# A change to a kernel

A Trainium2 kernel in raw Bass. Each change is traced through the code before it is run; then its result is given, and at the end why.

## The inputs

From the reference program:

~~~python
D_MODEL = 1024
BATCH = 1
SEQ = 1024
DEPTH = 1
GRID_W = 64
CTX_LEN = 256
MLA_HEADS = 8
QK_NOPE = 128
QK_ROPE = 64
V_DIM = 128
Q_LORA = 384
KV_LORA = 256
ROPE_BASE = 10000.0
ROPE_PAIRS = QK_ROPE // 4
Q_BLOCK = 128
ATTN_SCALE = (QK_NOPE + QK_ROPE) ** -0.5
MLA_WIDTH = MLA_HEADS * V_DIM
ML_HEADS = 4
ML_INNER = 1024
ML_HEAD_DIM = ML_INNER // ML_HEADS
QKV_BLOCK = 4
QKV_NBLK = ML_INNER // QKV_BLOCK
CONV_W = 5
CHUNK = 128
N_EXPERTS = 16
EXPERT_FF = 1024
CAP_FACTOR = 2
EPS = 1e-6
IN_SIZES = (Q_LORA, KV_LORA, QK_ROPE, ML_INNER, ML_INNER, D_MODEL, D_MODEL)
IN_DIM = Q_LORA + KV_LORA + QK_ROPE + 2 * ML_INNER + 2 * D_MODEL
DEPTH_2 = 2
D_MIX = D_MODEL
W_F = D_MIX // 4
W_ATT = D_MIX // 4
W_CONV = D_MIX // 4
W_POOL = D_MIX // 4
HEAD_DIM = 64
N_HEADS = W_ATT // HEAD_DIM
N_KV_HEADS = N_HEADS // 2
GQA = N_HEADS // N_KV_HEADS
KV_DIM = N_KV_HEADS * HEAD_DIM
ATT_SCALE = HEAD_DIM ** -0.5
ROPE_FREQS = HEAD_DIM // 4
ROPE_THETA = 10000.0
F_HEADS = 4
def setup_inputs(seed=0):
    out = dict(first_inputs(seed))
    for name, value in second_inputs(seed + 1).items():
        if name != "x":
            out[name + "_2"] = value
    return out
def setup_inputs(seed=0):
    import zlib
    import numpy as np
    out = dict(_drawn_inputs(seed))
    spreads = {}
    factors = {'ctx': 5.923,
     'c_ctx': 4.805,
     'b_mod': 3.984,
     'norm1': 8.0,
     'q_norm': 8.0,
     'w_uq': 4.228,
     'kv_norm': 8.0,
     'conv_b': 8.0,
     'ml_norm': 8.0,
     'ml_skip': 8.0,
     'norm2': 8.0,
     'final_norm': 2.93,
     'ctx_2': 8.0,
     'c_ctx_2': 6.458,
     'b_mod_2': 2.769,
     'q_gain_2': 23.506,
     'k_gain_2': 23.594,
     'conv_b_2': 42.648,
     'pool_scale_2': 10.571}
    for name, (base, spread) in spreads.items():
        noise = np.random.default_rng([zlib.crc32(name.encode()), seed]).standard_normal(out[name].shape)
        drawn = base * np.exp(spread * noise) if base else spread * noise
        out[name] = __import__('jax').numpy.asarray(drawn.astype(out[name].dtype))
    for name, factor in factors.items():
        out[name] = (out[name] * factor).astype(out[name].dtype)
    return out
~~~

## The kernel

This version passes the check below. Parts that the changes do not touch are left out, as marked.

~~~python
from contextlib import ExitStack
import numpy as np
import concourse.bass as bass
from concourse import mybir
F32 = mybir.dt.float32
FR = mybir.dt.float32r
I32 = mybir.dt.int32
U32 = mybir.dt.uint32
ALU = mybir.AluOpType
ACT = mybir.ActivationFunctionType
AX = mybir.AxisListType
ds = bass.ds
P = 128
BANK = 512
D = 1024
KD = D // P
# ... lines 17 to 34 left out
PA_NORM1, PA_QN, PA_KVN, PA_CB, PA_MLN, PA_SKIP, PA_CW, PA_BM = 0, 8, 11, 13, 21, 29, 37, 77
# ... lines 36 to 39 left out
T_Q, T_K, T_V, T_ZA, T_UF, T_ZF, T_B, T_C, T_H, T_ZC, T_UP, T_ZP = 0, 2, 3, 4, 6, 8, 10, 12, 14, 16, 18, 20
def tables():
    f = np.float32
    out = {"ident": np.eye(P, dtype=f), "rev": np.ascontiguousarray(np.eye(P, dtype=f)[::-1])}
# ... lines 44 to 61 left out
    for n, name in ((N_LAT, "lat"), (N_CTX, "ctx")):
# ... lines 63 to 65 left out
        norm = 1.0 / np.sqrt(n * 64.0)
        small = np.zeros((2, P, P))
        for b in (0, 64):
            small[0, b:b + 64, b:b + 64] = np.cos(2 * np.pi * d / 64) * norm
            small[1, b:b + 64, b:b + 64] = -np.sin(2 * np.pi * d / 64) * norm
# ... lines 71 to 82 left out
class Phase(ExitStack):
    def __init__(self, nc, tag, to=None):
        super().__init__()
        self.nc, self.tag, self.sems, self.to = nc, tag, [], to
    def sb(self, name, shape, dt=F32, side=None):
        return self.enter_context(self.nc.sbuf_tensor(f"{self.tag}_{name}", shape, dt, side=side))
    def ps(self, name, shape, dt=F32):
# ... lines 90 to 101 left out
class Steps:
    def __init__(self, eng, sem):
        self.eng, self.sem, self.n, self.base = eng, sem, 0, 0
# ... lines 105 to 111 left out
        mm = nc.tensor.matmul(out, lhsT, rhs, start=n == 0, stop=n == last)
# ... lines 113 to 128 left out
        mm = nc.tensor.matmul(out[:, c, :], xh[:, k], wl[:, k, cols], start=False, stop=k == KD - 1)
# ... lines 130 to 134 left out
def modulation(nc, g):
    io = g.io
    NB = 4
    with Phase(nc, "mod") as ph:
# ... lines 139 to 150 left out
        x = g.scratch[:, 0:NT * D].rearrange("p (t n) -> p t n", n=D)
        tp = ph.ps("tp", [P, 2, BANK])
        acc = ph.ps("acc", [P, BANK])
        row = ph.ps("row", [P, 2, BANK])
        ps = ph.ps("ps", [P, 2, BANK])
        pw = ph.ps("pw", [P, BANK])
        names = ("ident_in", "c_in", "par_in", "c_turned", "par_t", "par_c", "zero", "act_c", "dve_c", "row_full", "row_copied",
                 "mod_full", "gate_in", "built", "turned", "copied", "folded", "scaled", "stored", "rest_in", "picked",
                 "squared", "var_done", "root_done", "inv_done")
        (ident_in, c_in, par_in, c_turned, par_t, par_c, zero, act_c, dve_c, row_full, row_copied, mod_full, gate_in, built,
         turned, copied, folded, scaled, stored, rest_in, picked, squared, var_done, root_done, inv_done) = (
# ... lines 162 to 169 left out
        with nc.Block(no_gpsimd_drain=True) as block:
# ... lines 171 to 178 left out
            def _(sp):
# ... lines 180 to 188 left out
                sp.dma_start(g.ident[:], io["t_ident"]).then_inc(ident_in, 16)
# ... lines 190 to 210 left out
            def _(pe):
# ... lines 212 to 216 left out
                def columns(j):
                    pe.wait_ge(row_copied, j + 1)
                    for n in range(4):
                        at = 4 * j + n
                        mm = pe.transpose(acc[:, 2 * at:2 * at + 2], mrow[:, at * P:(at + 1) * P], g.ident[0:2, 0:2])
# ... lines 222 to 224 left out
                pe.transpose(tp[:, 0, 0:32], craw[:], g.ident[0:32, 0:32]).then_inc(c_turned, 1)
# ... lines 226 to 228 left out
                for side in range(2):
                    pe.transpose(tp[:, 1, side * P:(side + 1) * P], raw[:, side, :], g.ident[:]).then_inc(par_t, 1)
# ... lines 231 to 233 left out
                for n in range(6):
                    if n >= 2:
                        pe.wait_ge(copied, n - 1)
                    for k in range(4):
                        q, t = divmod(4 * n + k, KD)
                        mm = pe.transpose(ps[:, n % 2, k * P:(k + 1) * P], bd[:, q, t, :], g.ident[:])
                    mm.then_inc(turned, 1)
# ... lines 241 to 253 left out
            def _(act):
# ... lines 255 to 266 left out
                for l in range(2):
                    for half in (0, HD):
                        for at, gain in ((PB_QG, io["q_gain_2"]), (PB_KG, io["k_gain_2"])):
                            act.dma_start(raw[at + l:at + l + 1, 1, half:half + HD], gain[l:l + 1, :]).then_inc(par_in, 16)
# ... lines 271 to 275 left out
            def _(dve):
# ... lines 277 to 293 left out
                for side, dst in enumerate((g.pa, g.pb)):
# ... lines 295 to 305 left out
                for n in range(6):
                    dve.wait_ge(turned, n + 1)
                    dve.tensor_copy(bdt[:].rearrange("p q t n -> p (q t n)")[:, n * BANK:(n + 1) * BANK],
                                    ps[:, n % 2, :]).then_inc(copied, 1)
# ... lines 310 to 314 left out
                dve.tensor_copy(g.wg2[:].rearrange("p t n -> p (t n)"), pw[:, 0:32 * KD])
                scale_rows(2)
                row_out(3)
                scale_rows(3)
                dve.wait_ge(par_c, 2)
                dve.wait_ge(mod_full, 1)
                av = acc[:, 0:32].rearrange("p (n s) -> p n s", s=2)
                for s in range(2):
                    dve.tensor_tensor(g.mod1[:, s, :], av[:, :, s], g.pa[:, PA_BM:PA_BM + 16], ALU.add)
                scale_rows(4)
ROWS_FREE = 6
class TurnedRows:
    def __init__(self, nc, g, ph, segments, norm, mod, at_shift, at_scale, scratch, tp, loads):
        self.nc, self.g, self.norm, self.mod, self.at_shift, self.at_scale, self.tp = nc, g, norm, mod, at_shift, at_scale, tp
        self.tiles = [(s, col + t * P) for _, pairs, s, col in segments for t in range(2 * pairs)]
        self.rows_of = [src[t * P:(t + 1) * P, :] for src, pairs, _, _ in segments for t in range(2 * pairs)]
        self.x = scratch[:, 0:NT * D].rearrange("p (t n) -> p t n", n=D)
# ... lines 332 to 339 stand in the diff
            for n, src in enumerate(self.rows_of):
                sp.wait_ge(self.g.xn_stored[n % 2], 16 * (n // 2 + 1))
                if n == ROWS_FREE:
                    for j in range(2):
                        sp.wait_ge(self.g.xb_stored[j], 16 * self.g.n_xb[j])
                sp.dma_start(self.x[:, n, :], src).then_inc(self.x_in[n], 16)
        also(sp)
    def scalar(self, act, also):
        if self.x_in:
            for j in range(2):
                act.wait_ge(self.g.xn_stored[j], 8 * NT)
                act.wait_ge(self.g.xb_stored[j], 16 * self.g.n_xb[j])
        act.wait_ge(self.gain_done, 2)
        for n, (s, col) in enumerate(self.tiles):
# ... lines 354 to 360 stand in the diff
            act.wait_ge(self.out_a, n + 1)
            act.wait_ge(self.out_b, n + 1)
            act.activation(self.g.hT[:, :, col:col + P], self.y[:, n % 2], ACT.Copy).then_inc(self.high_done, 1)
            also(n)
    def gpsimd(self, pool):
        for n, (_, col) in enumerate(self.tiles):
            pool.wait_ge(self.high_done, n + 1)
            pool.tensor_tensor(self.g.hT_low[:, :, col:col + P], self.y[:, n % 2], self.g.hT[:, :, col:col + P].bitcast(F32),
                               ALU.subtract).then_inc(self.low_done, 1)
    def vector(self, dve, also):
        if self.x_in:
            for j in range(2):
                dve.wait_ge(self.g.xn_stored[j], 8 * NT)
                dve.wait_ge(self.g.xb_stored[j], 16 * self.g.n_xb[j])
        for s in range(2):
            dve.scalar_tensor_tensor(self.gain[:, s, :], self.mod[:, s, self.at_scale:self.at_scale + KD], 1.0, self.norm,
# ... lines 377 to 389 stand in the diff
        for n in range(NT):
            if self.x_in:
                pe.wait_ge(self.x_in[n], 16)
# ... lines 393 to 398 stand in the diff
                mm.then_inc(turned, 1)
            also(n)
class FinalRows:
    BUFS = 3
    def __init__(self, nc, g, ph, norm, mod, at_shift, at_scale, scratch, tp, spare):
        self.nc, self.g, self.norm, self.mod, self.at_shift, self.at_scale = nc, g, norm, mod, at_shift, at_scale
        self.tp = tp[:].rearrange("p b n -> p (b n)")
        self.x = scratch[:, 0:NT * D].rearrange("p (t n) -> p t n", n=D)
        self.fn = g.o[4][:, 0:D]
        self.y = [g.o[5 + j][:, 0:D].rearrange("p (k n) -> p k n", n=P) for j in range(self.BUFS)]
        self.junk = spare[:, 0:2 * D].rearrange("p (j n) -> p j n", j=2)
        self.diag = spare[:, 2 * D:2 * D + 2 * P].rearrange("p (j n) -> p j n", j=2)
        self.total = ph.sb("total", [P, NT, 2])
        self.var, self.root, self.inv = (ph.sb(n, [P, 2, 2]) for n in ("var", "root", "inv"))
        self.gain = ph.sb("gain", [P, 2, KD])
        names = ("fn_in", "gain_done", "first_sq", "second_sq", "var_done", "root_done", "inv_done", "xa_done",
                 "diag_done", "turned", "half_out", "out_done", "high_done", "low_done", "stored")
        (self.fn_in, self.gain_done, self.first_sq, self.second_sq, self.var_done, self.root_done, self.inv_done,
         self.xa_done, self.diag_done, self.turned, self.half_out, self.out_done, self.high_done, self.low_done,
         self.stored) = (ph.sem("n_" + n) for n in names)
        self.ctx_in = [ph.sem(f"ctx_in{n}") for n in range(CT)]
        self.x_in = [ph.sem(f"x_in{n}") for n in range(LT)]
# ... lines 421 to 437 left out
    def gpsimd(self, pool):
        for i in range(NT):
            pool.wait_ge(self.high_done, i + 1)
            col = i * P
            pool.tensor_tensor(self.g.hT_low[:, :, col:col + P], self.y[i % self.BUFS],
                               self.g.hT[:, :, col:col + P].bitcast(F32), ALU.subtract).then_inc(self.low_done, 1)
    def scalar(self, act, also):
# ... lines 445 to 455 left out
        def scales(i):
# ... lines 457 to 460 left out
            if i >= 2:
                act.wait_ge(self.turned, i - 1)
            act.activation(self.diag[:, i % 2], self.g.ident[:], ACT.Copy, scale=self.inv[:, i % 2, 1:2]).then_inc(self.diag_done, 1)
        def high(i):
            act.wait_ge(self.out_done, i + 1)
            act.activation(self.g.hT[:, :, i * P:(i + 1) * P], self.y[i % self.BUFS], ACT.Copy).then_inc(self.high_done, 1)
        act.wait_ge(self.gain_done, 2)
# ... lines 468 to 481 left out
    def vector(self, dve, also):
# ... lines 483 to 498 left out
        def modulated(i):
            s = 0 if self.lat(i) else 1
            dve.wait_ge(self.turned, i + 1)
            if i >= self.BUFS:
                dve.wait_ge(self.low_done, i - self.BUFS + 1)
            for k in range(KD):
                ins = dve.tensor_scalar(self.y[i % self.BUFS][:, k, :], self.tp[:, k * P:(k + 1) * P], self.gain[:, s, k:k + 1],
                                        self.mod[:, s, self.at_shift + k:self.at_shift + k + 1], ALU.mult, ALU.add)
# ... lines 507 to 509 left out
        for s in range(2):
            dve.scalar_tensor_tensor(self.gain[:, s, :], self.mod[:, s, self.at_scale:self.at_scale + KD], 1.0, self.norm,
                                     ALU.add, ALU.mult).then_inc(self.gain_done, 1)
        dve.wait_ge(self.gain_done, 2)
# ... lines 514 to 522 left out
    def tensor(self, pe, also):
        for n in range(NT):
            pe.wait_ge(self.diag_done, n + 1)
            for bank, out in ((0, self.half_out), (1, self.out_done)):
                if n:
                    pe.wait_ge(out, n)
                for k in range(4 * bank, 4 * bank + 4):
                    mm = self.nc.tensor.matmul(self.tp[:, k * P:(k + 1) * P], self.x[:, n, k * P:(k + 1) * P], self.diag[:, n % 2],
                                               start=True, stop=True)
            mm.then_inc(self.turned, 1)
# ... lines 533 to 580 left out
    src, at, _ = MOD_BLOCKS[n]
# ... lines 582 to 586 left out
def project_first(nc, g):
# ... lines 588 to 590 left out
    with Phase(nc, "in", g.carry) as ph:
# ... lines 592 to 598 left out
        ssq, sz, sg, so = (g.scratch[:, n * N_LAT:(n + 1) * N_LAT] for n in range(4))
        bias = g.scratch[:, 8 * BANK:9 * BANK]
        mrows = [g.scratch[:, n * BANK:(n + 1) * BANK] for n in (9, 2 * NT)]
        accs = [g.scratch[:, n * BANK:(n + 2) * BANK].rearrange("p (s n) -> p s n", s=2) for n in (10, 12)] + [
            ssq.rearrange("p (s n) -> p s n", s=2)]
        mw = g.scratch[:, 14 * BANK:(14 + 2 * QUARTERS) * BANK].rearrange("p (q k n) -> p q k n", q=QUARTERS, k=2)
        cos, sin = (g.scratch[:, (NT + n) * D:(NT + n + 1) * D] for n in range(2))
        grow = kr[0:96, 0:BANK]
        ps = ph.ps("ps", [P, 2, 3, BANK])
        tp = ph.ps("tp", [P, 2, BANK])
        ex, gacc = tp[:, 0, :], tp[:, 1, :]
        norm = TurnedRows(nc, g, ph, [(g.io["ctx"], CT // 2, 1, 0), (g.io["x"], LT // 2, 0, N_CTX)],
                          g.pa[:, PA_NORM1:PA_NORM1 + KD], g.mod1, 0, KD, g.scratch, tp, loads=False)
        early = {NT - 2: [(0, 0, 0)], NT - 1: [(0, 1, 0), (1, 0, 0)]}
        freed = [ph.sem(f"freed{j}") for j in range(2)]
        w_got = [ph.sem(f"w_got{j}") for j in range(QUARTERS)]
        key_split = ph.sem("key_split")
        row_out = [ph.sem(f"row_out{j}") for j in range(2)]
        names = ("high", "low", "used", "ex_full", "ex_dve", "ex_act", "cs_in", "zeroed", "sq_taken", "sums_ready",
                 "root_ready", "lat_done", "kpe_ready", "kpe_high", "tap", "conv_done", "xc_done", "gated", "x_out",
                 "s1_done", "s1_out", "so_out", "so_ready", "bias_in", "bias_used", "quarter", "mod_ready",
                 "row_ready", "dve_step", "gates_full", "grow_ready", "gt_full", "mul_step")
        (high, low, used, ex_full, ex_dve, ex_act, cs_in, zeroed, sq_taken, sums_ready, root_ready, lat_done,
         kpe_ready, kpe_high, tap, conv_done, xc_done, gated, x_out, s1_done, s1_out, so_out, so_ready, bias_in, bias_used,
# ... lines 623 to 631 left out
        def pieces(i):
            ctx = [(slice(0, N_CTX), ps[:, i % 2, 2, 0:N_CTX])] if len(chunks_of(FIRST[i][0])) == 3 else []
            return ctx + [(slice(N_CTX, N_ALL), ps[:, i % 2, 0:2, :].rearrange("p c n -> p (c n)"))]
        def lat_of(i):
            return ps[:, i % 2, 0:2, :].rearrange("p c n -> p (c n)")
# ... lines 637 to 640 left out
        with nc.Block(no_gpsimd_drain=True) as block:
            @block.sync
            def _(sp):
# ... lines 644 to 648 left out
                sp.wait_ge(norm.low_done, NT)
# ... lines 650 to 674 left out
            def _(pool):
                norm.gpsimd(pool)
# ... lines 677 to 714 left out
            def _(pe):
                def part(i, h, c):
                    slot = (2 * i + h) % HIGH_RING
                    c0, cn = ALL_CHUNKS[c]
                    cols, out = slice(c0, c0 + cn), ps[:, i % 2, c, 0:cn]
# ... lines 720 to 725 left out
                def ahead(n):
                    for i, h, c in early.get(n, ()):
                        pe.wait_ge(low, 2 * i + h + 1)
                        pe.wait_ge(norm.low_done, CT if c == 2 else CT + LT // 2)
# ... lines 730 to 741 left out
                def sum_squares(n):
# ... lines 743 to 746 left out
                    accumulate(nc, ex[:, 0:cn], [(g.ones[:], src)]).then_inc(ex_full, 1)
                def rotate(n):
                    c0, cn = LAT_CHUNKS[n]
                    pe.wait_ge(ex_dve, len(sums) + n)
                    accumulate(nc, ex[:, 0:cn], [(g.rot[:], kr[:, c0:c0 + cn])]).then_inc(ex_full, 1)
                def mod_rows(n):
# ... lines 753 to 760 left out
                    for i, s in enumerate(conds):
                        for h in range(parts):
                            row = 32 * (i * parts + h)
                            mm = nc.tensor.matmul(ex[row:row + 1, 0:wide], g.ones[:, 0:1], accs[n % 3][:, s, h * wide:(h + 1) * wide],
# ... lines 765 to 776 left out
                norm.tensor(pe, ahead)
                pe.wait_ge(norm.low_done, NT)
                for i, (name, t) in enumerate(FIRST):
# ... lines 780 to 796 left out
                    if i == GATES_OUT + 1:
                        pe.wait_ge(grow_ready, 3)
                        for q in range(4):
                            mm = pe.transpose(gacc[:, q * 96:(q + 1) * 96], grow[:, q * P:(q + 1) * P], g.ident[0:96, 0:96])
# ... lines 801 to 805 left out
            def _(act):
# ... lines 807 to 822 left out
                def silu(t):
# ... lines 824 to 829 left out
                    for a, b, n in ((OFF_CTX - PAD, 0, N_CTX), (OFF_LAT - PAD, N_CTX, N_LAT)):
                        ins = act.activation(xc[:, b:b + n], cv[:, a:a + n], ACT.Silu, bias=g.pa[:, PA_CB + t:PA_CB + t + 1])
# ... lines 832 to 869 left out
                def row(n):
# ... lines 871 to 877 left out
                    act.activation(mrow[:, 0:wide], ex[:, 0:wide], ACT.Copy).then_inc(ex_act, 1)
# ... lines 879 to 884 left out
                norm.scalar(act, lambda n: high_part(n // 2) if n % 2 and n // 2 < HIGH_RING else None)
# ... lines 886 to 908 left out
            def _(dve):
# ... lines 910 to 939 left out
                def variances(a, b):
                    for n in range(a, b):
# ... lines 942 to 944 left out
                        step(dve.tensor_scalar(dst, ex[:, 0:cn], 1.0 / ((QL, KL)[q] * P), EPS, ALU.mult, ALU.add))
                        dve.sem_inc(ex_dve, 1)
                    dve.sem_inc(sums_ready, 1)
                def normalise_q():
                    dve.wait_ge(root_ready, 1)
                    step(dve.reciprocal(ssq[:], ssq[:]))
                    for m in range(QL):
                        ins = dve.scalar_tensor_tensor(g.ql[:, m, :], g.ql[:, m, :], g.pa[:, PA_QN + m:PA_QN + m + 1],
                                                       ssq[:], ALU.mult, ALU.mult)
                def normalise_kv():
                    dve.wait_ge(root_ready, 2)
                    step(dve.reciprocal(ssk[:], ssk[:]))
                    for m in range(KL):
                        ins = dve.scalar_tensor_tensor(g.kl[:, m, :], g.kl[:, m, :], g.pa[:, PA_KVN + m:PA_KVN + m + 1],
                                                       ssk[:], ALU.mult, ALU.mult)
                    ins.then_inc(lat_done, 1)
                def key_rope():
                    dve.wait_ge(cs_in, 32)
                    t1 = sqt[:, 0:N_LAT]
                    for n, (c0, cn) in enumerate(LAT_CHUNKS):
                        a = c0 - N_CTX
                        dve.wait_ge(ex_full, len(sums) + n + 1)
                        step(dve.tensor_tensor(t1[:, a:a + cn], ex[:, 0:cn], sin[:, a:a + cn], ALU.mult))
# ... lines 968 to 975 left out
                def conv(t):
# ... lines 977 to 979 left out
                    for tp in range(TAPS):
                        src = xm[:, tp:tp + n_out]
                        cw = g.pa[:, PA_CW + tp * KD + t:PA_CW + tp * KD + t + 1]
# ... lines 983 to 995 left out
                norm.vector(dve, lambda n: low_piece(n // 2 - 1, n % 2))
# ... lines 997 to 1026 left out
def attention(nc, g):
    io = g.io
    with Phase(nc, "att", g.carry) as ph:
# ... lines 1030 to 1043 left out
        sc = ph.ps("sc", [P, 2, 3, BANK])
        tb = ph.ps("tb", [P, 2, BANK])
# ... lines 1046 to 1086 left out
        with nc.Block(no_gpsimd_drain=True) as block:
# ... lines 1088 to 1111 left out
            def _(pool):
                def gate(head, j, first):
                    pool.wait_ge(sm_in[j], (head - j) * 24 + 48)
                    x = xc[:, j:j + 1, :]
                    pool.tensor_tensor(x, x, g.pa[:, PA_SKIP + head:PA_SKIP + head + 1].rearrange("p (o n) -> p o n", o=1).to_broadcast(
# ... lines 1117 to 1360 left out
def gate_rows(nc, g):
    io = g.io
    with Phase(nc, "gro", g.carry) as ph:
# ... lines 1364 to 1373 left out
        tp_bank, cr_bank, mt, begin, colt = (ph.ps(n, [P, BANK]) for n in ("tp", "cr", "mt", "begin", "colt"))
        tp = tp_bank[:, 0:2 * P].rearrange("p (q n) -> p q n", q=2)
# ... lines 1376 to 1383 left out
        with nc.Block(no_gpsimd_drain=True) as block:
# ... lines 1385 to 1399 left out
            def _(pe):
# ... lines 1401 to 1404 left out
                mm.then_inc(turned, 1)
# ... lines 1406 to 1433 left out
            def _(dve):
# ... lines 1435 to 1442 left out
                dve.wait_ge(turned, 1)
# ... lines 1444 to 1488 left out
def mlstm(nc, g):
    io = g.io
    with Phase(nc, "mls", g.carry) as ph:
# ... lines 1492 to 1554 left out
        def bank(use):
            src = pb[:, use % 2, :]
            return src if use < V_USE else src.rearrange("p (a n) -> p a n", a=4 if S_USE <= use < K_USE else 2)
        with nc.Block(no_gpsimd_drain=True) as block:
# ... lines 1559 to 1665 left out
            def _(act):
                def evict(head, use):
                    act.wait_ge(full[use % 2], (head * USES + use) // 2 + 1)
                    act.activation(USE[use][0], bank(use), ACT.Copy).then_inc(act_out, 1)
# ... lines 1670 to 1736 left out
            def _(dve):
                step = Steps(dve, dve_step)
                def evict(head, use):
                    dve.wait_ge(full[use % 2], (head * USES + use) // 2 + 1)
                    dve.tensor_copy(USE[use][0], bank(use)).then_inc(dve_out, 1)
# ... lines 1742 to 1781 left out
def readout(nc, g):
    with Phase(nc, "rdo", g.carry) as ph:
        ss, hn = g.ss, g.hn
        s1 = ph.sb("s1", [P, KD, N_LAT])
        tp = ph.ps("tp", [P, 4, 2, BANK])
        names = ("var_done", "root_done", "inv_done", "even", "odd", "turned", "gated", "pooled")
        var_done, root_done, inv_done, even, odd, turned, gated, pooled = (ph.sem(n) for n in names)
        s1_in = [ph.sem(f"s1_in{t}") for t in range(KD)]
        by_pool = [t for t in range(KD) if t % 2 == 0]
        with nc.Block() as block:
# ... lines 1792 to 1802 left out
            def _(pe):
                for t in range(KD):
                    if t >= 4:
                        pe.wait_ge(gated, t - 3)
                    for c in range(LT):
                        if t == 0:
                            pe.wait_ge(odd if c % 2 else even, c // 2 + 1)
                        mm = pe.transpose(tp[:, t % 4, c // 4, (c % 4) * P:(c % 4 + 1) * P],
                                          g.hs[:, c, t * P:(t + 1) * P], g.ident[:])
                    mm.then_inc(turned, 1)
# ... lines 1813 to 1823 left out
            def _(dve):
# ... lines 1825 to 1832 left out
                for t in range(KD):
                    dve.wait_ge(s1_in[t], 16)
                    dve.wait_ge(turned, t + 1)
                    dve.scalar_tensor_tensor(hn[:, t, :], tp[:, t % 4].rearrange("p c n -> p (c n)"),
                                             g.pa[:, PA_MLN + t:PA_MLN + t + 1], s1[:, t, :], ALU.mult, ALU.mult).then_inc(gated, 1)
# ... lines 1838 to 1840 left out
def merge(nc, g):
    io = g.io
    with Phase(nc, "mrg", g.carry) as ph:
# ... lines 1844 to 1853 left out
        acc = ph.ps("acc", [P, 2, 2, BANK])
        tp = ph.ps("tp", [P, 2, BANK])
        lg = ph.ps("lg", [P, BANK])
        at = ph.ps("at", [P, BANK])
# ... lines 1858 to 1861 left out
        h2_done, turned, h2t_done, logits, nmax, exped, aff, aff_t, aff_c, dve_step = (ph.sem(n) for n in (
            "h2_done", "turned", "h2t_done", "logits", "nmax", "exped", "aff", "aff_t", "aff_c", "dve_step"))
        aff_clear = ph.sem("aff_clear")
        with nc.Block(no_gpsimd_drain=True) as block:
# ... lines 1866 to 1881 left out
            def _(pe):
# ... lines 1883 to 1888 left out
                def route_tile(n):
                    pe.wait_ge(h2_done, n + 1)
                    pe.wait_ge(h2t_done, 2 * n)
                    for b in range(2):
                        for k in range(4):
                            mm = pe.transpose(tp[:, b, k * P:(k + 1) * P],
                                              h2[:, n % 2, (4 * b + k) * P:(4 * b + k + 1) * P], g.ident[:])
                        mm.then_inc(turned, 1)
# ... lines 1897 to 1900 left out
                def turn_aff(n):
# ... lines 1902 to 1904 left out
                    nc.tensor.matmul(at[h:h + N_EXP, 0:P], pr[:, n % 2, :], g.ident[:], start=True, stop=True).then_inc(aff_t, 1)
# ... lines 1906 to 1914 left out
            def _(act):
# ... lines 1916 to 1931 left out
                for n in range(LT):
# ... lines 1933 to 1940 left out
                    for b in range(2):
                        act.wait_ge(turned, 2 * n + b + 1)
# ... lines 1943 to 2013 left out
    src = g.io[name][e].rearrange("(u k p) n -> u p k n", p=P, k=2)
# ... lines 2015 to 2017 left out
def route(nc, g):
    with Phase(nc, "rte", g.carry) as ph:
# ... lines 2020 to 2024 left out
        both = ph.sb("both", [P, 4, N_EXP])
        first = ph.sb("first", [P, N_EXP])
        diff = ph.sb("diff", [P, N_EXP])
        tp = ph.ps("tp", [P, BANK])
        dve_step, found, turned = (ph.sem(n) for n in ("dve_step", "found", "turned"))
        with nc.Block(no_gpsimd_drain=True) as block:
# ... lines 2031 to 2036 left out
            def _(dve):
# ... lines 2038 to 2047 left out
                dve.wait_ge(turned, 1)
# ... lines 2049 to 2056 left out
            def _(pe):
                pe.wait_ge(found, 1)
                for q, (src, row) in enumerate(((val, 0), (idf, 0), (val_r, 32), (idf_r, 32))):
                    mm = nc.tensor.matmul(tp[:, q * N_EXP:(q + 1) * N_EXP], src[:], g.ident[0:HALF_ROWS, row:row + N_EXP],
                                          start=True, stop=True)
                mm.then_inc(turned, 1)
def experts(nc, g):
    with Phase(nc, "exp", g.carry) as ph:
# ... lines 2065 to 2072 left out
        gate_ps, up_ps, tp, dn = (ph.ps(n, [P, 2, BANK]) for n in ("gate", "up", "tp", "dn"))
        flat = lambda ps: ps[:].rearrange("p b n -> p (b n)")
# ... lines 2075 to 2082 left out
        with nc.Block(no_gpsimd_drain=True) as block:
# ... lines 2084 to 2121 left out
            def _(pe):
# ... lines 2123 to 2134 left out
                def turn_x(e):
# ... lines 2136 to 2140 left out
                    for k in range(KD):
                        mm = pe.transpose(tp[:, k // 4, (k % 4) * P:(k % 4 + 1) * P], xs[:, e % 2, k * P:(k + 1) * P],
                                          g.ident[:])
                    mm.then_inc(x_turned, 1)
                def turn_hid(e):
                    pe.wait_ge(hid_done, e + 1)
                    pe.wait_ge(x_low, min(e + 2, N_EXP))
                    for k in range(FT):
                        mm = pe.transpose(tp[:, k // 4, (k % 4) * P:(k % 4 + 1) * P], hid[:, k * P:(k + 1) * P], g.ident[:])
# ... lines 2150 to 2190 left out
            def _(act):
# ... lines 2192 to 2196 left out
                def high_x(e):
                    act.wait_ge(x_turned, e + 1)
                    act.activation(xh[:, e % 2], flat(tp), ACT.Copy).then_inc(x_high, 1)
                def high_hid(e):
                    act.wait_ge(h_turned, e + 1)
                    act.activation(hh[:], flat(tp), ACT.Copy).then_inc(h_high, 1)
                def silu(e):
# ... lines 2204 to 2206 left out
                    act.activation(act_a[:], flat(gate_ps), ACT.Silu).then_inc(silu_done, 1)
# ... lines 2208 to 2226 left out
            def _(dve):
# ... lines 2228 to 2232 left out
                def low_x(e):
                    dve.wait_ge(x_high, e + 1)
                    dve.tensor_tensor(xl[:, e % 2], flat(tp), xh[:, e % 2].bitcast(F32), ALU.subtract).then_inc(x_low, 1)
                def low_hid(e):
                    dve.wait_ge(h_high, e + 1)
                    dve.tensor_tensor(hl[:], flat(tp), hh[:].bitcast(F32), ALU.subtract).then_inc(h_low, 1)
                def hidden(e):
# ... lines 2240 to 2243 left out
                    dve.tensor_tensor(hid[:], act_a[:], flat(up_ps), ALU.mult).then_inc(hid_done, 1)
                def weighted(e):
# ... lines 2246 to 2248 left out
                    dve.scalar_tensor_tensor(y[:, e % 2, :], flat(dn), g.gval[:, e:e + 1], g.g2[:], ALU.mult,
# ... lines 2250 to 2283 left out
def project_in(nc, g, l, last, streams, flat):
# ... lines 2285 to 2291 left out
    with Phase(nc, f"pr{l}", g.carry) as ph:
# ... lines 2293 to 2295 left out
        key_high, key_low = key_parts(g)
        s = [g.work[:, n, :] for n in range(2)]
        tc = s[0]
        up = g.work[:, 2:4, :]
        sin = ph.sb("sin", [P, N_LAT])
        pw = ph.sb("pw", [P, 2, P])
        ps = ph.ps("ps", [P, 2, 3, BANK])
        ex = ph.ps("ex", [P, 2, BANK])
        gains = g.pb[:, PB_NORM + l * KD:PB_NORM + (l + 1) * KD]
        if last:
            norm = TurnedRows(nc, g, ph, [(g.xn[0:N_CTX], CT // 2, 1, 0), (g.xn[N_CTX:], LT // 2, 0, N_CTX)], gains,
                              g.mod2, l * 24, l * 24 + KD, flat, ex, loads=True)
        else:
            norm = FinalRows(nc, g, ph, gains, g.mod2, l * 24, l * 24 + KD, flat, ex, up.rearrange("p j n -> p (j n)"))
        early = {NT - 2: [(0, 0, 0)], NT - 1: [(0, 1, 0), (1, 0, 0), (1, 1, 0)]}
        if not last:
            early = {NT - 5 + m: [(m // 2, m % 2, 2)] for m in range(HALF_RING)}
            early[NT - 1] = [(m // 2, m % 2, 0) for m in range(HALF_RING)]
        sq = [g.parts[:, at, :] for at in (UF_AT, UF_AT + 1, ZF_AT)]
        rs = g.parts[:, ZF_AT + 1, :]
        cb = g.parts[:, ZA_AT, :]
        cos = g.parts[:, ZA_AT + 1, 0:N_LAT]
        rc = g.parts[:, UF_AT:UF_AT + 2, :]
# ... lines 2319 to 2326 left out
        turned = {T_Q: 4, T_Q + 1: 6, T_K: 8}
        pooled = [(j, c) for j in range(2) for c in own]
        POOL_USE = 10
        def pieces(i):
            ctx = [(slice(0, N_CTX), ps[:, i % 2, 2, 0:N_CTX])] if len(chunks_of(ORDER[i])) == 3 else []
            return ctx + [(slice(N_CTX, N_ALL), ps[:, i % 2, 0:2, :].rearrange("p c n -> p (c n)"))]
# ... lines 2333 to 2339 left out
        with nc.Block(no_gpsimd_drain=True) as block:
            @block.sync
            def _(sp):
                def first_tiles(sp):
                    sp.dma_start(sin[:], io["t_sin"]).then_inc(cs_in, 16)
                norm.sync(sp, first_tiles)
                for m in range(HALF_RING, 2 * len(ORDER)):
                    if m == 2 * HALF_RING:
                        sp.wait_ge(norm.low_done, NT)
# ... lines 2349 to 2362 left out
            def _(pool):
                norm.gpsimd(pool)
# ... lines 2365 to 2372 left out
            def _(pe):
                def part(i, h, c):
                    slot = (2 * i + h) % HALF_RING
                    c0, cn = ALL_CHUNKS[c]
                    cols, out = slice(c0, c0 + cn), ps[:, i % 2, c, 0:cn]
# ... lines 2378 to 2383 left out
                def ahead(n):
                    for i, h, c in early.get(n, ()):
                        pe.wait_ge(low, 2 * i + h + 1)
                        pe.wait_ge(norm.low_done, CT if c == 2 else CT + LT // 2)
# ... lines 2388 to 2398 left out
                def into_ex(n, make):
                    if n >= 2:
                        pe.wait_ge(ex_free, n - 1)
                    make(ex[:, n % 2, :]).then_inc(ex_full, 1)
# ... lines 2403 to 2414 left out
                def turn(tile):
# ... lines 2416 to 2418 left out
                    for n, (c0, cn) in enumerate(LAT_CHUNKS, turned[tile]):
# ... lines 2420 to 2427 left out
                norm.tensor(pe, ahead)
                pe.wait_ge(norm.low_done, NT)
# ... lines 2430 to 2443 left out
            def _(act):
# ... lines 2445 to 2460 left out
                def evict(i):
# ... lines 2462 to 2465 left out
                    if i == 0 and not last:
                        act.wait_ge(norm.stored, 16 * LT)
# ... lines 2468 to 2511 left out
                if last:
                    norm.scalar(act, lambda n: high_part(n // 2) if n % 2 and n // 2 < HALF_RING else None)
                else:
                    norm.scalar(act, lambda n: high_part(n - 1) if 1 <= n < 1 + HALF_RING else None)
# ... lines 2516 to 2530 left out
            def _(dve):
# ... lines 2532 to 2568 left out
                def variances():
                    dve.wait_ge(ex_full, 1)
                    step(dve.tensor_scalar(g.rq[:, lo // P:].rearrange("p c h -> p (c h)"), ex[:, 0, lo // P * 4:4 * NT],
                                           1.0 / HD, EPS, ALU.mult, ALU.add))
                    dve.sem_inc(ex_free, 1)
                    for n, (c0, cn) in enumerate(ALL_CHUNKS, 1):
                        dve.wait_ge(ex_full, n + 1)
                        step(dve.tensor_scalar(rs[:, c0:c0 + cn], ex[:, n % 2, 0:cn], 1.0 / HD, EPS, ALU.mult, ALU.add))
# ... lines 2577 to 2590 left out
                def rope(tile):
# ... lines 2592 to 2596 left out
                    for n, (c0, cn) in enumerate(LAT_CHUNKS, turned[tile]):
                        dve.wait_ge(ex_full, n + 1)
                        step(dve.tensor_tensor(t1[:, c0 - N_CTX:c0 - N_CTX + cn], ex[:, n % 2, 0:cn],
# ... lines 2600 to 2625 left out
                def pool_out(n):
# ... lines 2627 to 2629 left out
                    step(dve.scalar_tensor_tensor(g.o[6 + j][:, c0:c0 + cn], ex[:, n % 2, 0:cn],
# ... lines 2631 to 2645 left out
                if last:
                    norm.vector(dve, lambda n: low_piece(n // 2 - 1, n % 2))
                else:
                    norm.vector(dve, lambda n: low_part(n - 1) if 1 <= n < 1 + HALF_RING else None)
# ... lines 2650 to 2681 left out
def attention_2(nc, g, l, last, prefetch):
    with Phase(nc, f"at{l}", g.carry) as ph:
        flat = g.wo[:].rearrange("p k n -> p (k n)")
        pT = flat[:, 0:4 * NT * P].rearrange("p (j t n) -> p j t n", j=4, t=NT)
# ... lines 2686 to 2688 left out
        p = flat[:, 4 * NT * P:6 * NT * P].rearrange("p (j n) -> p j n", j=2)
        st = ph.sb("st", [P, 2, 2])
        total, inv = ph.sb("total", [P, 4]), ph.sb("inv", [P, 8])
        sc = ph.ps("sc", [P, 2, 3, BANK])
        tb = ph.ps("tb", [P, 2, BANK])
# ... lines 2694 to 2706 left out
        bank = {"e0": 0, "e1": 1, "tails": 0, "o0": 1, "o1": 0, "out": 1}
# ... lines 2708 to 2711 left out
        bank_of = {f: f[1] % 2 if f[0] == "v" else bank[f[1]] for f in fills}
# ... lines 2713 to 2723 left out
        with nc.Block(no_gpsimd_drain=True) as block:
# ... lines 2725 to 2728 left out
            def _(pe):
                def turn(f, srcs):
                    b = bank_of[f]
                    await_left(pe, f, 1)
                    for k, src in enumerate(srcs):
                        mm = pe.transpose(tb[:, b, k * P:(k + 1) * P], src, g.ident[:])
# ... lines 2735 to 2743 left out
                def output(u):
# ... lines 2745 to 2756 left out
                    for side in range(2):
                        rows_out = slice(side * HD, (side + 1) * HD)
                        n = (2 * u + side) % 8
                        mm = nc.tensor.matmul(tb[rows_out, b, P:2 * P], inv[:, n:n + 1].to_broadcast([P, HD]), g.ident[:],
# ... lines 2761 to 2788 left out
            def _(act):
# ... lines 2790 to 2800 left out
                def copy_four(u, what):
                    n, t0 = 2 * u + "eo".index(what[0]), 4 * int(what[1])
                    copy_turned((u, what), pT[:, n % 4, t0:t0 + 4, :].rearrange("p t d -> p (t d)"), tb[:, bank[what], :])
                def copy_tails(u):
                    n, t0 = 2 * u % 4, units[u][2] // P - 2
                    copy_turned((u, "tails"), pT[:, n:n + 2, t0:t0 + 2, :].rearrange("p i t d -> p i (t d)"),
                                tb[:, bank["tails"], :].rearrange("p (i n) -> p i n", i=2))
# ... lines 2808 to 2835 left out
            def _(dve):
# ... lines 2837 to 2844 left out
                def leave(u):
                    j, q0, _ = units[u]
                    y, b = g.o[2 + j][:, q0:q0 + P], bank["out"]
# ... lines 2848 to 2887 left out
def fourier(nc, g, l, streams):
    with Phase(nc, f"f{l}", g.carry) as ph:
        turned = ph.sb("turned", [P, 2, 2, BANK])
# ... lines 2891 to 2899 left out
        A = ph.ps("a", [P, 4, BANK])
# ... lines 2901 to 2908 left out
        with nc.Block(no_gpsimd_drain=True) as block:
# ... lines 2910 to 2919 left out
            def _(pe):
# ... lines 2921 to 2927 left out
                def turn(c0, half, fo, dst):
                    for s in range(2):
                        pe.wait_ge(folded, 2 * (0 if half == BANK else 1) + s + 1)
                        pe.wait_ge(first_done, 1 if half == BANK else 2)
                        for f in range(2):
                            for k in range(half // P):
                                bank = A[:, 2 * s + f, k * P:(k + 1) * P] if half == BANK else \
# ... lines 2935 to 2963 left out
                middle(BANK, turned, A[:, 1, 0:4]).then_inc(spectrum, 1)
                pe.wait_ge(odd_turned, 2)
                transform(BANK, turned, g.dft, 1, lambda s, f: B[:, 2 * f + s, :]).then_inc(spectrum, 1)
# ... lines 2967 to 2981 left out
            def _(act):
# ... lines 2983 to 2985 left out
                for f in range(2):
                    act.wait_ge(turn_full, 3 + f)
                    act.activation(turned[:, 1, f, :], A[:, 2 + f, :], ACT.Copy).then_inc(odd_turned, 1)
# ... lines 2989 to 2995 left out
            def _(dve):
                step = Steps(dve, dve_step)
                u = g.parts[:, UF_AT:UF_AT + 2, :]
                for c0, half, fo, *_ in work:
# ... lines 3000 to 3003 left out
                    if half == BANK:
                        for f in range(2):
                            dve.wait_ge(turn_full, f + 1)
                            dve.tensor_copy(turned[:, 0, f, :], A[:, f, :]).then_inc(even_turned, 1)
# ... lines 3008 to 3203 left out
def layer(nc, g, l, sb):
# ... lines 3205 to 3207 left out
    with ExitStack() as outer:
        parts = ExitStack()
        g.parts = sb("parts", [P, N_PARTS, N_ALL], parts, tag=f"l{l}", side="right")
        flat = g.parts[:].rearrange("p t n -> p (t n)")
# ... lines 3212 to 3259 left out
        g.ident, g.rev, g.ones, g.block64, g.rot = (sb(n, [P, P]) for n in ("ident", "rev", "ones", "block64", "rot"))
        g.causal = sb("causal", [P, 2, P])
        g.pa = sb("pa", [P, P])
        g.pb = sb("pb", [P, P])
        g.mod1 = sb("mod1", [P, 2, 16])
# ... lines 3265 to 3268 left out
        g.mod2 = sb("mod2", [P, 2, 48])
# ... lines 3270 to 3282 left out
        g.scratch = sb("scratch", [P, (NT + 2) * D], scr, side="right")
# ... lines 3284 to 3367 left out
~~~

## The check

Each version is built for the chip and then run in the instruction-level simulator with its race detector on. The run must end, and the outputs must be finite and agree with the reference within bounds. A version can fail by a data race, a semaphore race, a deadlock, NaN or inf, wrong values, a read of memory that it has not written, or a refusal by the build. The simulator fills memory that was never written with NaN and refuses most reads of bytes that still belong to an earlier tile.

## Change 1, to the kernel above

~~~diff
--- before.py
+++ after.py
@@ -332,8 +332,8 @@
         self.y = scratch[:, NT * D:(NT + 2) * D].rearrange("p (j k n) -> p j k n", j=2, k=KD)
         self.gain = ph.sb("gain", [P, 2, KD])
         self.x_in = [ph.sem(f"x_in{n}") for n in range(len(self.tiles))] if loads else None
-        names = ("gain_done", "turned_a", "turned_b", "out_a", "out_b", "high_done", "low_done")
-        (self.gain_done, self.turned_a, self.turned_b, self.out_a, self.out_b, self.high_done, self.low_done) = (
+        names = ("gain_done", "turned_a", "turned_b", "out_a", "out_fourth", "out_b", "high_done", "low_done")
+        (self.gain_done, self.turned_a, self.turned_b, self.out_a, self.out_fourth, self.out_b, self.high_done, self.low_done) = (
             ph.sem("n_" + n) for n in names)
     def sync(self, sp, also):
         if self.x_in:
@@ -354,7 +354,7 @@
             act.wait_ge(self.turned_a, n + 1)
             if n >= 2:
                 act.wait_ge(self.low_done, n - 1)
-            for k in range(KD // 2):
+            for k in range(KD // 2 - 1):
                 ins = act.activation(self.y[:, n % 2, k, :], self.tp[:, 0, k * P:(k + 1) * P], ACT.Identity,
                                      bias=self.mod[:, s, self.at_shift + k:self.at_shift + k + 1], scale=self.gain[:, s, k:k + 1])
             ins.then_inc(self.out_a, 1)
@@ -377,13 +377,17 @@
                                      ALU.add, ALU.mult).then_inc(self.gain_done, 1)
         dve.wait_ge(self.gain_done, 2)
         for n, (s, _) in enumerate(self.tiles):
-            dve.wait_ge(self.turned_b, n + 1)
+            dve.wait_ge(self.turned_a, n + 1)
             if n >= 2:
                 dve.wait_ge(self.low_done, n - 1)
-            for k in range(KD // 2, KD):
-                ins = dve.tensor_scalar(self.y[:, n % 2, k, :], self.tp[:, 1, k % 4 * P:(k % 4 + 1) * P],
+            for k in range(KD // 2 - 1, KD):
+                if k == KD // 2:
+                    dve.wait_ge(self.turned_b, n + 1)
+                ins = dve.tensor_scalar(self.y[:, n % 2, k, :], self.tp[:, k // 4, k % 4 * P:(k % 4 + 1) * P],
                                         self.gain[:, s, k:k + 1], self.mod[:, s, self.at_shift + k:self.at_shift + k + 1],
                                         ALU.mult, ALU.add)
+                if k == KD // 2 - 1:
+                    ins.then_inc(self.out_fourth, 1)
             ins.then_inc(self.out_b, 1)
             also(n)
     def tensor(self, pe, also):
@@ -393,6 +397,8 @@
             for bank, out, turned in ((0, self.out_a, self.turned_a), (1, self.out_b, self.turned_b)):
                 if n:
                     pe.wait_ge(out, n)
+                if n and bank == 0:
+                    pe.wait_ge(self.out_fourth, n)
                 for k in range(4 * bank, 4 * bank + 4):
                     mm = pe.transpose(self.tp[:, bank, (k % 4) * P:(k % 4 + 1) * P], self.x[:, n, k * P:(k + 1) * P],
                                       self.g.ident[:])
~~~

### Trace

1. The hunks, in order.
- Hunk 1: `TurnedRows` gains one semaphore, `out_fourth`; the name tuple and the unpacking both grow from 7 to 8.
- Hunk 2: the ScalarE loop shrinks from `range(KD // 2)` to `range(KD // 2 - 1)`. It reads `self.tp[:, 0, k * P:(k + 1) * P]` and writes `self.y[:, n % 2, k, :]` for k = 0, 1, 2; `out_a` now rides on k = 2.
- Hunk 3: the first VectorE wait moves from `turned_b` to `turned_a`. The loop runs k = 3..7, reads `self.tp[:, k // 4, ...]`, waits on `turned_b` at k = 4, and increments `out_fourth` at k = 3.
- Hunk 4: TensorE gains `pe.wait_ge(self.out_fourth, n)` before it refills bank 0.

2. Shapes and banks. `KD = D // P` = 8 and `BANK = 512`. In `project_first`, `tp = ph.ps("tp", [P, 2, BANK])` is float32, so `tp[:, 0, :]` is 512 × 4 = 2048 bytes per partition, one whole bank, and `tp[:, 1, :]` is the next. In `project_in` with `last`, the same role falls to `ex = ph.ps("ex", [P, 2, BANK])`, of the same shape. All accesses span 128 partitions, hence all four quadrants.

3. Index coverage. Is every block of `y` still written once per tile? ScalarE writes k = 0, 1, 2 from columns 0:128, 128:256 and 256:384 of bank 0. VectorE at k = 3 has `k // 4` = 0 and `k % 4 * P` = 384, so it reads columns 384:512 of bank 0. At k = 4..7, `k // 4` = 1 and the columns run 0:512 of bank 1, as before. TensorE writes block k at `self.tp[:, bank, (k % 4) * P:(k % 4 + 1) * P]`, which matches. All eight blocks are covered with the right source.

4. Arithmetic of block 3. ScalarE computed Identity of `scale * in + bias`, with `scale=self.gain[:, s, k:k + 1]` and the shift as bias. VectorE computes `ALU.mult` by the same gain column, then `ALU.add` of the same shift column. The formula is unchanged, to within a rounding. The operands are legal: one PSUM tensor input, two float32 pointer scalars and an SBUF output.

5. Written before read. Does VectorE read block 3 too early? `mm.then_inc(turned, 1)` sits on the last transpose of each bank, k = 3 for bank 0. That transpose is the writer of columns 384:512, and `dve.wait_ge(self.turned_a, n + 1)` waits for its completion. For k = 4..7, `dve.wait_ge(self.turned_b, n + 1)` is now inside the loop, ahead of the first bank 1 read. Values: n = 0 waits for 1 and 1, n = 3 for 4 and 4, the last tile for NT and NT. The definition of `NT` is left out. Both waits can be met.

6. Refill of bank 0 by TensorE. For n ≥ 1 the transposes of bank 0 wait on `out_a` ≥ n and `out_fourth` ≥ n. `out_a` rides on the last ScalarE read (k = 2) and `out_fourth` on the only VectorE read of bank 0 (k = 3). At n = 1 both values are 1, posted by tile 0. At n = NT − 1 both are NT − 1, and each count ends at NT. Bank 1 still waits on `out_b` ≥ n, attached to k = 7. The write-after-read edge from both readers is closed by these two waits.

7. Increments on one instruction. At k = 3 `ins.then_inc(self.out_fourth, 1)` is attached; after the loop `ins` is the k = 7 instruction, which takes `out_b`. No instruction carries two increments, and each of these two semaphores has one producer engine that adds 1 per tile. Each wait value is therefore met by one definite increment, and no semaphore race arises.

8. Deadlock. Tile 0: TensorE waits only on its loads and posts `turned_a` = 1 and `turned_b` = 1. VectorE then posts `out_fourth` = 1 and `out_b` = 1, and ScalarE posts `out_a` = 1. Tile 1 on TensorE needs only those three. At n = 2 both engines wait on `low_done` ≥ 1, which follows `high_done` ≥ 1, which follows `out_a` and `out_b` of tile 0. The earlier wait on `turned_a` adds no cycle, since `turned_a` is posted before `turned_b` in the same trip.

9. The `y` buffer. The reader is `act.activation(self.g.hT[...], self.y[:, n % 2], ACT.Copy)`, behind `act.wait_ge(self.out_a, n + 1)` and `act.wait_ge(self.out_b, n + 1)`. Block 3 is now written by VectorE four instructions before the one that posts `out_b`. The Trainium skill's page "PSUM — Partial Sum Buffer" states that the VectorE queue is strict FIFO and that an increment attached to an engine instruction fires on its completion; blocks 4 to 6 rest on the same edge. The overwrite of slot `n % 2` at k = 3 comes after `dve.wait_ge(self.low_done, n - 1)`, which covers the GpSimd read of tile n − 2 and, through `high_done`, the ScalarE read. The two engines write disjoint blocks of `y`.

10. Two readers of bank 0. Does anything order the VectorE read at k = 3 against the ScalarE reads at k = 0..2 of the same tile? Before the change ScalarE alone read bank 0 and VectorE alone read bank 1. Now, at n = 0:
- ScalarE: `gain_done` ≥ 2, then `act.wait_ge(self.turned_a, n + 1)`, then three reads of bank 0.
- VectorE: `gain_done` ≥ 2, then `dve.wait_ge(self.turned_a, n + 1)`, then one read of bank 0.
Both engines are released by the same increment of `turned_a`. VectorE has no wait on `out_a` before k = 3, and ScalarE has no wait on `out_fourth` at all. The ScalarE wait on `out_b` comes after its three reads. At n ≥ 2 both add `low_done` ≥ n − 1, which is again common to both and orders neither against the other. An indirect edge through TensorE reaches only the previous tile: `turned_a` = n + 1 follows `out_a` ≥ n and `out_fourth` ≥ n.

11. Does the difference in columns help? ScalarE touches columns 0:384 and VectorE 384:512. The same PSUM page states that two engines on one bank and quadrant at once raise a collision error, a ScalarE read with a VectorE read included, whether they touch the same bytes or disjoint columns; colliding readers mostly get wrong data. Different quadrants would be safe, but both accesses cover partitions 0..127. The pair is an unordered access to one bank by two engines, on every tile, first at n = 0 in `project_first`.

12. Remaining places. After the loop `ex, gacc = tp[:, 0, :], tp[:, 1, :]` reuse the banks behind `pe.wait_ge(norm.low_done, NT)`, which follows `out_b` of the last tile and so the k = 3 read. One more semaphore per phase is small growth; the total cannot be formed, as the other allocations are left out. `FinalRows` is untouched.

13. Weighing. Indices, values, write-before-read, refill waits and progress all close. One fault stands: the ScalarE reads of `tp[:, 0, 0:384]` and the VectorE read of `tp[:, 0, 384:512]` share a bank with no semaphore between them. The missing order holds on every schedule and appears at the first tile. The forecast is a data race in the form of a PSUM bank conflict.

Verdict before the run: it fails with a data race (chance of passing: 7 in 100).

### Result

The version failed with a data race.

~~~text
PsumBankConflict: PSUM bank conflict (core 0): Activation READ(in_tp) and the earlier DVE READ(in_tp) both use PSUM bank 6, partitions 0-31, and nothing orders them: the earlier instruction is DVE instruction #67 and engine Activation is only synchronized with DVE instructions through #66.
Prior Instruction I-3995 : DVE TensorScalarPtr wait:S[in_n_turned_a]>=1 out=[dt.float32@g_scratch_set+10624:[[12288, 128], [1, 128]]] in=[dt.float32@in_tp_set+384:[[1024, 128], [1, 128]], dt.float32@in_gain_set+11:[[16, 128], [1, 1]], dt.float32@g_mod1_set+19:[[32, 128], [1, 1]]] op0=AluOpType.mult reverse0=False op1=AluOpType.add reverse1=False apply_transpose=False is_tensor_scalar_addr=False is_scalar_tensor_tensor=False is_tensor_tensor_scan=False negate_second_output=False  update:S[in_n_out_fourth]++1
Current Instruction I-3386 : ACT Activation wait:S[in_n_turned_a]>=1 out=[dt.float32@g_scratch_set+10240:[[12288, 128], [1, 128]]] in=[dt.float32@in_tp_set:[[1024, 128], [1, 128]], dt.float32@g_mod1_set+16:[[32, 128], [1, 1]], dt.float32@in_gain_set+8:[[16, 128], [1, 1]], 0] func=ActivationFunctionType.Identity 
~~~

## Trying a fix

Step 10 found it: DVE instruction #67, the k = 3 read at `in_tp_set+384`, and ScalarE's k = 0 read of bank 6 both wait only for `in_n_turned_a` >= 1. VectorE must wait for `out_a`, posted by ScalarE's last bank 0 read.

~~~diff
--- before.py
+++ after.py
@@ -379,4 +379,5 @@
         for n, (s, _) in enumerate(self.tiles):
             dve.wait_ge(self.turned_a, n + 1)
+            dve.wait_ge(self.out_a, n + 1)
             if n >= 2:
                 dve.wait_ge(self.low_done, n - 1)
~~~

The k = 3 read now follows ScalarE's k = 2 read of the same tile. The next tile's ScalarE reads follow it through `out_fourth`, the refill and `turned_a`. Later `out_a` increments are ordered after the counted ones on ScalarE, so the extra wait adds no semaphore race. A cycle would need ScalarE to await this tile's VectorE work before its reads; the printed waits ask only for earlier tiles. The left-out `high_part` is a small remaining risk. Chance of passing: 93 in 100.

The patched version passed the check.

The run confirms that the fault is cured in the simulator; the patched version was not run on a chip. It adds more order than needed: blocks 4 to 7 read bank 1, yet also wait for `out_a`, which gives up their overlap with ScalarE's reads of the same tile. "VectorE must wait for `out_a`" is too strong: ScalarE could wait for `out_fourth` instead. "Only for earlier tiles" omits `gain_done`, posted before the tiles, and `turned_a`, which asks TensorE for this tile's bank 0.

## Why change 1 failed

The deciding rule comes from the Trainium skill, page "PSUM — Partial Sum Buffer": two engines must not use one bank and quadrant at once, even for two reads of disjoint columns.

Before the change, `range(KD // 2)` gave ScalarE all of bank 0 and VectorE read only bank 1, so each had one reader.

On a chip, reads that overlap raise a collision error and mostly return wrong data.

The trace in hindsight. Steps 10 and 11 decided it, with the right pair of engines, tile and phase.

Step 8 is false in "Tile 1 on TensorE needs only those three": with `loads=True` it also waits on `pe.wait_ge(self.x_in[n], 16)`. Step 8 also passed over the `also(n)` callbacks, whose bodies are partly left out, and step 12 rested on left-out users of `ex` and `gacc`. Step 9 took completion order from a strict FIFO queue; the patched version keeps that `out_b` edge, and its pass settles nothing about the chip.

The message settles `NT`, left open in step 5: 12288 = (NT + 2) × 1024 gives 10. The trace named no second fault, and the run of the patched version shows none.

To carry over. When part of a PSUM evacuation moves from ScalarE to VectorE or back, list the engines that touch each bank and quadrant, and check that no other engine touches the moved block's bank in the same quadrants, or that semaphores order the two engines' accesses. A common wait on the producer does not order them, and disjoint columns do not help.
